# A change to a kernel

A Trainium2 kernel in raw Bass. Each change is traced through the code before it is run; then its result is given, and at the end why.

## The inputs

From the reference program:

~~~python
D_MODEL = 2048
BATCH = 1
SEQ = 256
DEPTH = 2
GRID_W = 64
CTX_LEN = 256
EPS = 1e-6
HEAD_DIM = 128
A_WIDTH = D_MODEL // 2
A_CH = 128
A_GROUPS = A_WIDTH // A_CH
CHUNK = 128
B_HEADS = (D_MODEL // 2) // HEAD_DIM
B_KV_HEADS = max(1, B_HEADS // 4)
B_GROUP = B_HEADS // B_KV_HEADS
B_Q_W = B_HEADS * HEAD_DIM
B_KV_W = B_KV_HEADS * HEAD_DIM
Q_BLOCK = 128
ROPE_THETA = 10000.0
AXIS_DIM = HEAD_DIM // 2
AB_SPLITS = (A_WIDTH, 2 * A_WIDTH, 3 * A_WIDTH, 3 * A_WIDTH + B_Q_W,
             3 * A_WIDTH + B_Q_W + B_KV_W, 3 * A_WIDTH + B_Q_W + 2 * B_KV_W)
AB_IN_W = 3 * A_WIDTH + 2 * B_Q_W + 2 * B_KV_W
AB_OUT_W = A_WIDTH + B_Q_W
DN_K_HEADS = D_MODEL // HEAD_DIM
DN_V_HEADS = 2 * DN_K_HEADS
DN_K_W = DN_K_HEADS * HEAD_DIM
DN_V_W = DN_V_HEADS * HEAD_DIM
DN_QKV_W = 2 * DN_K_W + DN_V_W
DN_IN_W = DN_QKV_W + DN_V_W + 4 * DN_V_HEADS
DN_CHUNK = 64
CONV_K = 5
kernel_name = 'hybrid_prefix_gmlp_gqa_gdn'
F32 = jnp.float32
_drawn_inputs = setup_inputs
def setup_inputs(seed: int = 0) -> dict:
    key = jax.random.key(seed)
    ks = jax.random.split(key, 20)
    n_even = (DEPTH + 1) // 2
    n_odd = DEPTH // 2
    def nrm(k, shape, scale):
        return jax.random.normal(k, shape, F32) * scale
    dt = jnp.exp(jax.random.uniform(ks[16], (n_odd, 2, DN_V_HEADS), F32,
                                    math.log(1e-3), math.log(1e-1)))
    return {
        'x': nrm(ks[0], (BATCH, SEQ, D_MODEL), 1.0),
        'c': nrm(ks[1], (BATCH, D_MODEL), 1.0),
        'ctx': nrm(ks[2], (BATCH, CTX_LEN, D_MODEL), 1.0),
        'c_ctx': nrm(ks[3], (D_MODEL,), 1.0),
        'norm_w': 1.0 + nrm(ks[4], (DEPTH, D_MODEL), 0.02),
        'ada_w': nrm(ks[5], (DEPTH, D_MODEL, 3 * D_MODEL), 0.5 * D_MODEL ** -0.5),
        'ada_b': nrm(ks[6], (DEPTH, 3 * D_MODEL), 0.02),
        'ab_w_in': nrm(ks[7], (n_even, D_MODEL, AB_IN_W), D_MODEL ** -0.5),
        'ab_w_out': nrm(ks[8], (n_even, AB_OUT_W, D_MODEL), AB_OUT_W ** -0.5),
        'sgu_w': nrm(ks[9], (n_even, A_GROUPS, CHUNK, CHUNK), CHUNK ** -0.5),
        'sgu_b': nrm(ks[10], (n_even, A_GROUPS, CHUNK), 0.02),
        'q_norm_w': 1.0 + nrm(ks[11], (n_even, HEAD_DIM), 0.02),
        'k_norm_w': 1.0 + nrm(ks[12], (n_even, HEAD_DIM), 0.02),
        'dn_w_in': nrm(ks[13], (n_odd, D_MODEL, DN_IN_W), D_MODEL ** -0.5),
        'dn_conv_w': nrm(ks[14], (n_odd, CONV_K, DN_QKV_W), CONV_K ** -0.5),
        'dn_a_log': jnp.log(jax.random.uniform(ks[15], (n_odd, 2, DN_V_HEADS), F32, 1.0, 16.0)),
        'dn_dt_bias': dt + jnp.log(-jnp.expm1(-dt)),
        'dn_norm_w': 1.0 + nrm(ks[17], (n_odd, HEAD_DIM), 0.02),
        'dn_w_out': nrm(ks[18], (n_odd, DN_V_W, D_MODEL), DN_V_W ** -0.5),
        'final_norm_w': 1.0 + nrm(ks[19], (D_MODEL,), 0.02),
    }
def setup_inputs(seed=0):
    import zlib
    import numpy as np
    out = dict(_drawn_inputs(seed))
    spreads = {}
    factors = {'norm_w': 7.126,
     'ada_b': 2.78,
     'sgu_b': 8.0,
     'q_norm_w': 8.0,
     'k_norm_w': 8.0,
     'dn_norm_w': 8.0,
     'final_norm_w': 2.912}
    for name, (base, spread) in spreads.items():
        noise = np.random.default_rng([zlib.crc32(name.encode()), seed]).standard_normal(out[name].shape)
        drawn = base * np.exp(spread * noise) if base else spread * noise
        out[name] = jnp.asarray(drawn.astype(out[name].dtype))
    for name, factor in factors.items():
        out[name] = (out[name] * factor).astype(out[name].dtype)
    return out
~~~

## The kernel

This version passes the check below. Parts that the changes do not touch are left out, as marked.

~~~python
from contextlib import ExitStack
import numpy as np
import concourse.bass as bass
from concourse import mybir
F32 = mybir.dt.float32
F32R = mybir.dt.float32r
U8 = mybir.dt.uint8
ALU = mybir.AluOpType
ACT = mybir.ActivationFunctionType
AX = mybir.AxisListType.X
P = 128
D = 2048
KT = D // P
SEG = 256
T = 2 * SEG
NT = T // P
HD = 128
HALF = 8
AW = D // 2
GROUPS = AW // P
QH = (D // 2) // HD
KVH = QH // 4
KH = D // HD
VH = 2 * KH
LEVELS = 7
B = 32
# ... lines 27 to 29 left out
SCALE = HD ** -0.5
RAW = 4
RING = 6
# ... lines 33 to 71 stand in the diff
MIXC = [("ws", GROUPS * P), ("cos", SEG), ("sin", SEG), ("rot", P)]
def offsets(table):
    out, n = {}, 0
# ... lines 75 to 78 left out
SO, NSMALL = offsets(SMALL)
MO, NMIX = offsets(MIXC)
class Chain:
    def __init__(self, eng, sem):
        self.eng, self.sem, self.n = eng, sem, 0
    def link(self, ins):
# ... lines 85 to 91 stand in the diff
            return ctx.enter_context(nc.sbuf_tensor(name, shape, dt))
        used = {}
        def sem(name):
            if name not in used:
                used[name] = ctx.enter_context(nc.semaphore(name))
            return used[name]
        hh = sb("hh", [P, KT * T], F32R)
        hl = sb("hl", [P, KT * T], F32R)
        raw = sb("raw", [P, RAW, HALF * P])
        wh = sb("wh", [P, SPLIT, HALF * P], F32R)
        wl = sb("wl", [P, SPLIT, HALF * P], F32R)
        sm = sb("sm", [P, NSMALL])
        mk = sb("mk", [P, NMASK], U8)
        ones = sb("ones", [P, P])
        mod = sb("mod", [P, 2 * 3 * KT, 2])
        affa = sb("affa", [P, KT, 2])
        eps = sb("eps", [P, 2])
        def smc(name):
            return sm[:, SO[name][0]:SO[name][1]]
        scope = ExitStack()
        count = [0]
        def cut(width, dt=F32):
            count[0] += 1
            return scope.enter_context(nc.sbuf_tensor(f"scratch{count[0]}", [P, width], dt))[:, :]
        ident = smc("ident")
        hhv = hh[:, :].rearrange("p (k t) -> p k t", t=T)
        hlv = hl[:, :].rearrange("p (k t) -> p k t", t=T)
# ... lines 119 to 132 stand in the diff
        n_full = [cut(T), cut(T)]
        n_t = [cut(T), cut(T)]
        def norm_t(layer, k):
            return xres[:, k % 8, :] if layer else n_t[k % 2]
        def norm_full(layer, k):
# ... lines 138 to 144 stand in the diff
        vva = cut(KVH * T)
        a_sq = cut(T)
# ... lines 147 to 175 left out
        PFall, VNall, SRall = [cut(NT * T) for _ in range(3)]
# ... lines 177 to 188 left out
        acc = [cut(T), cut(T)]
# ... lines 190 to 206 left out
        def col(kind, h, t, u):
            n = kind * 16 + t * 4 + u
            return ckb[h % 2][:, n:n + 1]
        def coef(kind, h, t):
            n = kind * 16 + t * 4
            return cfb[h % 2][:, n:n + 4].rearrange("p (u o) -> p u o", o=1).to_broadcast([P, 4, P])
# ... lines 213 to 218 left out
        def over4(ap):
            return ap.rearrange("p (o n) -> p o n", o=1).to_broadcast([P, 4, P])
        def each_v(ap):
            return ap.rearrange("p (d o n) -> p d o n", o=1, n=P).to_broadcast([P, 2, 2, P])
# ... lines 223 to 226 left out
        def first(dr, half):
            return 2 * half + dr
        def last(dr, half):
            return 2 * half + 1 - dr
        def halfs(n):
            return slice(2 * n * B, 2 * (n + 1) * B)
# ... lines 233 to 238 left out
        pb = [ctx.enter_context(nc.psum_tensor(f"bank{i}", [P, T], F32)) for i in range(8)]
        PA, PB = pb[0], pb[1]
        base_bank = [pb[2 + g][:, :].rearrange("p (m s n) -> p m s n", s=2, n=B) for g in range(2)]
# ... lines 242 to 259 stand in the diff
                eng.wait_ge(sem("front_done"), h - SPLIT + 1)
            eng.activation(fh[h % SPLIT], ring[ring_slot("half", h)], ACT.Copy).then_inc(sem("front_hi"), 1)
        def front_split_lo(eng, h):
            eng.wait_ge(sem("front_hi"), h + 1)
            eng.tensor_tensor(fl[h % SPLIT], ring[ring_slot("half", h)], fh[h % SPLIT].bitcast(F32), ALU.subtract)\
               .then_inc(sem("front_lo"), 1)
# ... lines 266 to 284 left out
        def wait_lo(eng, s):
            o = s - NDELTA
            if lo_by_dve(s):
                eng.wait_ge(sem("rear_lo_dve"), o // 2 + 1)
            else:
                eng.wait_ge(sem("rear_lo"), s + 1 if o < 0 else NDELTA + o // 2 + 1)
        def rear_load(eng, s, src):
            if s >= RAW:
                wait_lo(eng, s - RAW)
            eng.dma_start(raw[:, s % RAW, :], src).then_inc(sem(f"rear_in{s % RAW}"), 16)
        def rear_split_hi(eng, s):
            eng.wait_ge(sem(f"rear_in{s % RAW}"), (s // RAW + 1) * 16)
            o = s - NDELTA
            if o >= 5:
                eng.wait_ge(sem("rear_done"), s - 4)
            elif o >= SPLIT:
                eng.wait_ge(sem("ylo_ready"), KH)
            elif s >= SPLIT:
                eng.wait_ge(sem("rear_done"), s - SPLIT + 1)
            eng.activation(buffers(s)[0], raw[:, s % RAW, :], ACT.Copy).then_inc(sem("rear_hi"), 1)
        def rear_split_lo(eng, s):
            eng.wait_ge(sem("rear_hi"), s + 1)
            eng.tensor_tensor(buffers(s)[1], raw[:, s % RAW, :], buffers(s)[0].bitcast(F32), ALU.subtract)\
               .then_inc(sem("rear_lo_dve" if lo_by_dve(s) else "rear_lo"), 1)
        @block.sync
        def _(sp):
            sp.dma_start(sm[:, :], small).then_inc(sem("small_in"), 16)
            sp.dma_start(mbuf, xT).then_inc(sem("x_in"), 16)
# ... lines 313 to 320 stand in the diff
            for a in range(NEARLY):
                ada_loads(a, 0, 8)
                for h in SOONER.get(a, ()):
                    half_loads(w_in0, 0, h, h + 1)
            half_loads(w_in0, 0, 3, RING)
# ... lines 326 to 347 stand in the diff
            sp.wait_ge(sem("x1_ready"), 2 * KT)
            sp.dma_start(keep_x1, xv[:, :, SEG:T]).then_inc(sem("x1_kept"), 16)
            for s in range(2, 10):
                rear_load(sp, s, w_in1[s, :, :])
            def grow_load(h):
                if h >= 2:
                    sp.wait_ge(sem("w6_made"), h - 1)
                sp.dma_start(CTb[h % 2], keep_g[h:h + 1, :].to_broadcast([P, NT * T])).then_inc(sem(f"grow_in{h % 2}"), 16)
            def y_store(h):
                sp.wait_ge(sem("ylo_ready"), h + 1)
                sp.dma_start(keep_y[0, h, :, :], yh.bitcast(F32)).then_inc(sem("y_kept"), 16)
                sp.dma_start(keep_y[1, h, :, :], yl.bitcast(F32)).then_inc(sem("y_kept"), 16)
            sp.wait_ge(sem("gt_copied"), 1)
            for t in range(NT):
                for dr in range(2):
                    p0 = (t % 2) * 2 * VH + dr * VH
                    dst = keep_g.rearrange("i (t d v n) -> i t d v n", t=NT, d=2, v=2)[:, t, dr, :, :]
# ... lines 365 to 367 left out
            for i in range(KH):
                base = 10 + 12 * i
                if i < KH - 1:
                    rear_load(sp, base, w_in1[base, :, :])
                    rear_load(sp, base + 1, w_in1[base + 1, :, :])
                    grow_load(i + 1)
                    for s in range(base + 2, base + 8):
                        rear_load(sp, s, w_in1[s, :, :])
                    if i:
                        y_store(i - 1)
                    for s in range(base + 8, base + 12):
                        rear_load(sp, s, w_in1[s, :, :])
# ... lines 380 to 387 left out
            for h in range(KH - 1):
                back = sem("g_kept" if h < KH // 2 else "y_back")
                sp.dma_start(hh[:, h * T:(h + 1) * T].bitcast(F32), keep_y[0, h, :, :]).then_inc(back, 16)
                sp.dma_start(hl[:, h * T:(h + 1) * T].bitcast(F32), keep_y[1, h, :, :]).then_inc(back, 16)
            sp.wait_ge(sem("ylo_ready"), KH)
            sp.wait_ge(sem("x1_kept"), 16)
            sp.dma_start(x1, keep_x1).then_inc(sem("x1_back"), 16)
# ... lines 395 to 408 left out
        def _(pe):
            def ada(a, first, last, bank):
                for e in range(first, last):
                    ring_wait(pe, "mod", 8 * a + e)
                    unit = ring[ring_slot("mod", 8 * a + e)]
                    for b in range(2):
                        k = 2 * e + b
                        q = 32 * (k % 4)
                        done = pe.matmul(bank[q:q + 32, :], silc[:, 32 * k:32 * k + 32], unit[:, b * T:(b + 1) * T],
                                         start=(k < 4), stop=(k >= KT - 4))
                    done.then_inc(sem("ada_done"), 1)
            def ada_sum(a, bank):
                pe.wait_ge(sem("rows_ready"), a + 1)
                for m in range(4):
                    done = pe.matmul(bank[:, 2 * m:2 * m + 2], mrow[a % 2][:, m * P:(m + 1) * P], smc("pick"),
                                     start=True, stop=True)
                done.then_inc(sem("ada_summed"), 1)
# ... lines 426 to 428 left out
            def front_half(h, ps, first, last, ready=None, part=None):
                pe.wait_ge(sem("front_lo"), h + 1)
                w, r = fh[h % SPLIT], fl[h % SPLIT]
                for k in range(HALF):
                    kk = (h % 2 if part is None else part) * HALF + k
                    if ready:
                        pe.wait_ge(sem(ready), kk + 1)
                    pe.matmul(ps, w[:, k * P:(k + 1) * P], hhv[:, kk, :], start=first and k == 0, stop=False)
                    pe.matmul(ps, w[:, k * P:(k + 1) * P], hlv[:, kk, :], start=False, stop=False)
                    done = pe.matmul(ps, r[:, k * P:(k + 1) * P], hhv[:, kk, :], start=False,
                                     stop=last and k == HALF - 1)
                done.then_inc(sem("front_done"), 1)
            def front_tile(h, ps, ready=None):
                front_half(h, ps, True, False, ready)
                front_half(h + 1, ps, False, True, ready)
# ... lines 444 to 446 left out
            for a in range(NEARLY):
                if a >= 2:
                    pe.wait_ge(sem("mod_added"), a - 1)
# ... lines 450 to 471 left out
            def vv_turn(g):
                pe.wait_ge(sem("kv_copied"), KVH + g + 1)
# ... lines 474 to 477 left out
            front_half(2, pb[0][:, :], False, True, "h_lo", 1)
            front_half(3, pb[1][:, :], False, True, None, 1)
            pe.wait_ge(sem("mod_added"), NEARLY)
# ... lines 481 to 488 left out
            def attend(n):
                kv = n // (GROUPS // KVH)
# ... lines 491 to 493 left out
                for s in range(2):
                    pe.matmul(pb[7][:, 0:SEG], vva[:, kv * T + s * P:kv * T + (s + 1) * P],
                              a_pt[:, s * SEG:(s + 1) * SEG], start=(s == 0), stop=(s == 1))
                for s in range(NT):
                    done = pe.matmul(pb[7][:, SEG:T], vva[:, kv * T + s * P:kv * T + (s + 1) * P],
# ... lines 499 to 505 stand in the diff
                if n:
# ... lines 507 to 526 stand in the diff
                if n:
                    pe.wait_ge(sem("a_merged"), n)
                else:
                    pe.wait_ge(sem("vv_ready"), KVH)
# ... lines 531 to 540 stand in the diff
                    done = pe.matmul(dst, a_q[:, t * P:(t + 1) * P],
                                     kTa[:, kv * T:kv * T + (SEG if t < 2 else T)], start=True, stop=True)
                done.then_inc(sem("scored"), 1)
                pe.wait_ge(sem("vn_ready"), n + 1)
                for t in range(NT):
                    done = pe.matmul(pb[5][:, t * P:(t + 1) * P], a_vn[:, t * P:(t + 1) * P],
# ... lines 547 to 555 stand in the diff
                        done = pe.transpose(pb[6][:, s * SEG + t * P:s * SEG + (t + 1) * P],
                                            a_p[:, t * SEG + s * P:t * SEG + (s + 1) * P], ident)
# ... lines 558 to 565 left out
            attend(GROUPS - 1)
            for t in range(KT):
                if t >= 4:
                    pe.wait_ge(sem("x1_ready"), 2 * (t - 3))
                front_tile(HOUT + 2 * t, pb[OBANK[t % 4]][:, :], "merged_lo" if t == 0 else None)
            square_sum(1)
            def products(s, k0, k1, ps, t0, t1, first, last, ready=None):
                w, r = buffers(s)
                for k in range(k0, k1):
                    kk = (s % 2) * HALF + k
                    if ready:
                        pe.wait_ge(sem(ready), KT + kk + 1)
                    pe.matmul(ps, w[:, k * P:(k + 1) * P], hhv[:, kk, t0:t1], start=first and k == k0, stop=False)
# ... lines 579 to 581 left out
                if k1 == HALF:
# ... lines 583 to 960 left out
        def _(act):
# ... lines 962 to 984 left out
            def ada_rows(a, bank):
                act.wait_ge(sem("ada_done"), 8 * (a + 1))
                if a >= 2:
                    act.wait_ge(sem("ada_summed"), a - 1)
                act.activation(mrow[a % 2], bank[:, :], ACT.Copy).then_inc(sem("rows_ready"), 1)
            act.wait_ge(sem("small_in"), 16)
            act.wait_ge(sem("consts"), 4)
            act.activation(silc.rearrange("p (k n) -> p k n", n=32)[:, :, 0:2],
                           smc("cond").rearrange("p (k n) -> p k n", n=2), ACT.Silu).then_inc(sem("sil_ready"), 1)
# ... lines 994 to 1027 left out
            def k_root(g):
# ... lines 1029 to 1031 left out
                act.activation(a_rinv, pb[3 - g][:, :], ACT.Sqrt, scale=1.0 / HD, bias=eps[:, 0:1])\
# ... lines 1033 to 1044 left out
            front_split_hi(act, HMIX)
            front_split_hi(act, HMIX + 1)
            kv_copy(3)
            def pt_copy(n):
                for s, bank in enumerate((6, 3, 4)):
# ... lines 1050 to 1052 left out
                    act.activation(a_pt[:, s * T:(s + 1) * T], pb[bank][:, :], ACT.Copy).then_inc(sem("pt_copied"), 1)
            def gb_silu(n):
                act.wait_ge(sem("front_done"), HMIX + 10 * n + 10)
# ... lines 1056 to 1063 stand in the diff
                    pt_copy(n - 1)
                else:
                    for g in range(KVH):
# ... lines 1067 to 1074 left out
                else:
                    act.wait_ge(sem("k_summed"), KVH)
# ... lines 1077 to 1079 left out
                front_split_hi(act, h + 5)
                act.wait_ge(sem("front_done"), h + 4)
# ... lines 1082 to 1088 stand in the diff
                   .then_inc(sem("q_root"), 1)
                front_split_hi(act, h + 6)
                front_split_hi(act, h + 7)
                front_split_hi(act, h + 8)
                act.wait_ge(sem("v_var"), n + 1)
                act.activation(a_col[:, 8:12], a_col[:, 4:8], ACT.Sqrt, scale=1.0 / P, bias=eps[:, 1:2])\
                   .then_inc(sem("v_root"), 1)
                front_split_hi(act, h + 9)
                act.wait_ge(sem("front_done"), h + 8)
# ... lines 1098 to 1104 stand in the diff
                for t in range(NT):
                    src = pb[6][:, t * SEG:(t + 1) * SEG] if t < 2 else pb[1 + t][:, :]
                    dst = a_p[:, t * SEG:(t + 1) * SEG] if t < 2 else a_p[:, T + (t - 2) * T:T + (t - 1) * T]
                    act.activation(dst, src, ACT.Exp, bias=a_col[:, 20 + t:21 + t], scale=SCALE,
# ... lines 1109 to 1111 left out
            gb_silu(GROUPS - 1)
            pt_copy(GROUPS - 1)
            act.wait_ge(sem("front_done"), HOUT)
            act.wait_ge(sem("a_merged"), GROUPS)
            for k in range(KT):
                if k >= GROUPS:
                    act.wait_ge(sem("b_merged"), k - GROUPS + 1)
                act.activation(hhv[:, k, :], xv[:, k, :], ACT.Copy).then_inc(sem("merged_hi"), 1)
            for t in range(KT):
                for h in range(HOUT + 2 * t + 2, min(HOUT + 2 * t + 4, NHALF0)):
# ... lines 1122 to 1142 left out
            act.activation(b_t[3], b_t[2], ACT.Ln, bias=1.0).then_inc(sem("soft_ready"), 1)
# ... lines 1144 to 1166 left out
            def silu_k(h):
                act.wait_ge(sem("k_conv"), h + 1)
                act.activation(kT[h % 2], acc[0], ACT.Silu).then_inc(sem("k_silu"), 1)
            def silu_q(h):
                act.wait_ge(sem("q_conv"), h + 1)
                ch.link(act.activation(qT[h % 2], acc[1][:, 0:SEG], ACT.Silu))
                act.activation(acc[1][:, SEG:T], qT[h % 2], ACT.Square).then_inc(sem("dq_squared"), 1)
            def silu_v(h, v):
                act.wait_ge(sem("v_conv"), 2 * h + v + 1)
                act.activation(acc[v], acc[v], ACT.Silu).then_inc(sem("v_silu"), 1)
            def silu_z(h, bank):
# ... lines 1178 to 1180 left out
                act.activation(zs, bank[:, :], ACT.Silu).then_inc(sem("z_silu"), 1)
# ... lines 1182 to 1342 left out
        def _(dve):
# ... lines 1344 to 1347 left out
            dve.memset(silc, 0.0).then_inc(sem("consts"), 1)
            dve.wait_ge(sem("small_in"), 16)
            def ada_add(a, bank):
                tile = BLOCKS[a] * 4
                bias = sm[:, SO["ada_b"][0] + tile:SO["ada_b"][0] + tile + 4]
                dve.wait_ge(sem("ada_summed"), a + 1)
                dve.tensor_tensor(mod[:, tile:tile + 4, :], bank[:, 0:8].rearrange("p (n c) -> p n c", c=2),
                                  bias.rearrange("p (n o) -> p n o", o=1).to_broadcast([P, 4, 2]), ALU.add)\
                   .then_inc(sem("mod_added"), 1)
            def affine(layer, k0, k1, added):
                m = layer * 3 * KT + KT
                nw = sm[:, SO["norm_w"][0] + layer * KT + k0:SO["norm_w"][0] + layer * KT + k1]
                dve.wait_ge(sem("mod_added"), added)
                dve.scalar_tensor_tensor(out=affa[:, k0:k1, :], in0=mod[:, m + k0:m + k1, :], scalar=1.0,
                                         in1=nw.rearrange("p (k o) -> p k o", o=1).to_broadcast([P, k1 - k0, 2]),
                                         op0=ALU.add, op1=ALU.mult).then_inc(sem("aff_ready"), 1)
# ... lines 1364 to 1366 left out
            def norm_scale(layer, k):
# ... lines 1368 to 1371 left out
                if layer:
# ... lines 1373 to 1376 left out
                    ins = dve.tensor_scalar(norm_full(1, k)[:, SEG:T], norm_t(1, k)[:, SEG:T], affa[:, k, 1:2],
                                            mod[:, m, 1:2], ALU.mult, ALU.add)
# ... lines 1379 to 1383 left out
            ada_add(0, pb[2])
            for p in range(4):
                for a in range(max(1, 2 * p), 2 * p + 2):
                    ada_add(a, pb[2 + a % 2])
# ... lines 1388 to 1390 left out
                for k in range(4 * p, 4 * p + 4):
                    norm_scale(0, k)
# ... lines 1393 to 1398 stand in the diff
                dve.scalar_tensor_tensor(out=dst, in0=dst, scalar=w, in1=a_rinv, op0=ALU.mult, op1=ALU.mult)\
                   .then_inc(sem(done), 1)
            def rope(dst, turned, value, done):
# ... lines 1402 to 1404 left out
                dve.tensor_tensor(dst, dst, a_rot, ALU.add).then_inc(sem(done), 1)
            dve.wait_ge(sem("mix_in"), 32)
            for g in range(KVH):
                head_norm(kTa[:, g * T:(g + 1) * T], smc("k_w"), "k_root", g + 1, "k_normed")
            for g in range(KVH):
                dve.wait_ge(sem("k_normed"), g + 1)
                rope(kTa[:, g * T + SEG:(g + 1) * T], "k_rotated", g + 1, "k_ready")
            def b_merge(n):
# ... lines 1413 to 1425 stand in the diff
                if n:
                    dve.wait_ge(sem("mixed"), n)
# ... lines 1428 to 1431 left out
                mean = a_col[:, 12:16].rearrange("p (t o) -> p t o", o=1).to_broadcast([P, NT, P])
# ... lines 1433 to 1435 left out
                   .then_inc(sem("v_var"), 1)
                dve.wait_ge(sem("v_root"), n + 1)
# ... lines 1438 to 1443 stand in the diff
                dve.reduce_max(a_col[:, 28:30], pb[6][:, :].rearrange("p (t s) -> p t s", s=SEG), axis=AX)
                dve.reduce_max(a_col[:, 30:31], pb[3][:, :], axis=AX)
# ... lines 1446 to 1450 left out
                rep = sgub[:, n * P:(n + 1) * P].rearrange("p (o n) -> p o n", o=1).to_broadcast([P, NT, P])
                ch.link(dve.tensor_tensor(xv[:, n, :].rearrange("p (t n) -> p t n", n=P),
                                          pb[5][:, :].rearrange("p (t n) -> p t n", n=P), rep, ALU.add))
                dve.tensor_tensor(xv[:, n, :], xv[:, n, :], a_ug, ALU.mult).then_inc(sem("a_merged"), 1)
                dve.wait_ge(sem("exp_done"), 4 * (n + 1))
                ch.link(dve.reciprocal(a_col[:, 32:36], a_col[:, 24:28]))
# ... lines 1457 to 1463 stand in the diff
                   .then_inc(sem("merged_lo"), 1)
            dve.wait_ge(sem("front_done"), HOUT)
            for k in range(4):
                merged_lo(k)
            b_merge(GROUPS - 1)
# ... lines 1469 to 1474 stand in the diff
                    sl = slice(s * SEG, (s + 1) * SEG)
# ... lines 1476 to 1481 stand in the diff
            for k in range(KT):
                norm_scale(1, k)
# ... lines 1484 to 1486 left out
            for t in range(NT):
                for dr in range(2):
                    o = (2 * t + dr) * VH
                    dve.tensor_tensor(b_t[0][:, o:o + VH], ba[:, chunk(t, dr), dr, 1, :], dtb[:, dr, :], ALU.add)
# ... lines 1491 to 1496 left out
            ch.link(dve.tensor_tensor(b_t[3], b_t[3], b_t[0], ALU.add))
# ... lines 1498 to 1504 left out
            def flat(kind):
                return colv[:, kind * 8:kind * 8 + 8, :].rearrange("p r h -> p (r h)")
            def conv_tap(dst, src, h, n, width, j):
                o3 = dst.rearrange("p (s t) -> p s t", t=SEG)
                i3 = src.rearrange("p (s t) -> p s t", t=SEG)
                k = (2, 0, 1, 3, 4)[j]
                w0 = SO["conv_w"][0] + h * 20 + n * 5 + k
                tap = sm[:, w0:w0 + 1]
                if j == 0:
                    ch.link(dve.tensor_scalar(dst, src, tap, None, ALU.mult))
# ... lines 1515 to 1548 left out
            def coefficients(h):
# ... lines 1550 to 1552 left out
                for kind, src in enumerate((BETA, BEKD)):
# ... lines 1554 to 1556 left out
                    for b in range(2):
                        for dr in range(2):
                            by = pv[:, :, b if dr == 0 else 1 - b].rearrange("p (a o) -> p a o", o=1)\
                                .to_broadcast([P, 2, 2])
                            last = dve.tensor_tensor(dst[:, :, b, dr, :], cv[:, :, b, dr, :], by, ALU.mult)
# ... lines 1562 to 1564 left out
            SMALL = mk[:, 6 * P:].rearrange("p (l o u n) -> p l o u n", o=1, u=4, n=B)
# ... lines 1566 to 1568 left out
            def read_kk(h):
# ... lines 1570 to 1574 left out
                for b in range(2):
                    for dr in range(2):
                        m = STRICT[:, dr:dr + 1, :].to_broadcast([P, 2, P])
                        last = dve.tensor_tensor(out5[:, :, b, dr, :], in4[:, :, b if dr == 0 else 1 - b, :], m, ALU.mult)
                last.then_inc(sem("kk_read"), 1)
            def read_kq(h):
                dve.wait_ge(sem("kq_made"), h + 1)
                dve.tensor_scalar(epsq[h % 2], PA[:, SEG:SEG + NT], EPS * HD, EPS * EPS * HD, ALU.mult, ALU.add)
                for t in range(2):
                    for dr in range(2):
                        c = t if dr == 0 else 1 - t
                        last = dve.tensor_tensor(KQM[:, (2 * t + dr) * P:(2 * t + dr + 1) * P],
# ... lines 1587 to 1593 left out
            def outputs(h):
                dve.wait_ge(sem("o_copied"), h + 1)
                for tt in range(2):
                    for v in range(2):
                        o = (2 * tt + v) * P
                        last = dve.scalar_tensor_tensor(
# ... lines 1600 to 1602 left out
                for tt in range(2):
                    for v in range(2):
                        o = (2 * tt + v) * P
                        last = dve.scalar_tensor_tensor(
# ... lines 1607 to 1609 left out
            def root_argument(h):
                dve.wait_ge(sem("so_ready"), h + 1)
                dve.scalar_tensor_tensor(out=rin, in0=so, scalar=1.0 / HD, in1=epsq[h % 2], op0=ALU.mult,
                                         op1=ALU.add).then_inc(sem("rin_ready"), 1)
            def gate(h):
# ... lines 1615 to 1617 left out
                for n in range(4):
                    ns = slice(n * P, (n + 1) * P)
                    last = dve.scalar_tensor_tensor(out=yb[:, ns], in0=ob[:, ns], scalar=o_rstd[:, n:n + 1],
# ... lines 1621 to 1669 left out
            def scan_r(i, t):
                dve.wait_ge(sem("ks_made"), 3 * i + t)
                for u in range(4):
                    c = chunk(t, u // 2)
                    last = dve.scalar_tensor_tensor(
# ... lines 1675 to 1683 left out
            def scan_s(i, t):
# ... lines 1685 to 1689 left out
                for u in range(4):
                    us = slice(u * P, (u + 1) * P)
                    last = dve.scalar_tensor_tensor(out=SR[t][:, us], in0=SR[t - 1][:, us], scalar=col(GL, i, t, u),
# ... lines 1693 to 1784 left out
            for t in range(KT):
# ... lines 1786 to 1788 left out
                dve.scalar_tensor_tensor(out=x1[:, t, :], in0=(pb[2 + t % 2] if t else PA)[:, 0:SEG],
                                         scalar=mod[:, 5 * KT + t, 1:2], in1=x1[:, t, :],
                                         op0=ALU.mult, op1=ALU.add).then_inc(sem("x2_ready"), 1)
# ... lines 1792 to 1799 left out
        def _(pool):
            def add_squares(layer, k):
# ... lines 1802 to 1805 left out
                pool.tensor_tensor(n_acc, n_acc, n_sq[k % 2], ALU.add).then_inc(sem("n_added"), 1)
# ... lines 1807 to 1881 left out
            def add_final(k):
# ... lines 1883 to 1885 left out
                pool.tensor_tensor(f_acc, f_acc, f_sq[k % 2], ALU.add).then_inc(sem("n_added"), 1)
# ... lines 1887 to 1896 left out
def halves(w):
    rows, cols = w.shape
    parts = rows // (HALF * P)
# ... lines 1900 to 1907 stand in the diff
def tokens_last(a):
    return a.T.reshape(KT, P, -1).transpose(1, 0, 2).reshape(P, -1)
def columns(v):
    return np.asarray(v).reshape(-1, P).T
def constants():
    r = np.arange(P)
    ident = np.eye(P, dtype=np.float32)
    tri = np.concatenate([r[:, None] <= r[None, :], r[:, None] >= r[None, :]], 1).astype(np.float32)
# ... lines 1916 to 1918 left out
    def turned(l):
        return np.tile(np.concatenate([l[:B, :B], l[:B, :B], l[:B, :B].T, l[:B, :B].T], 1), (P // B, 1))
    masks = np.concatenate([m for l in lo[5:] for m in (l, l.T)] + [strict.T, strict] + [turned(l) for l in lo[:5]], 1).astype(np.uint8)
    level0 = turned(lo[0].T).astype(np.float32)
    axis = HD // 2
    row = np.repeat(np.arange(SEG // 64), 64).astype(np.float32)
    colm = np.tile(np.arange(64), SEG // 64).astype(np.float32)
    freqs = (np.float32(10000.0) ** (-np.arange(0, axis, 2, dtype=np.float32) / np.float32(axis))).astype(np.float32)
    ang = np.concatenate([row[:, None] * freqs, row[:, None] * freqs, colm[:, None] * freqs, colm[:, None] * freqs], 1)
    rot = np.zeros((P, P), np.float32)
# ... lines 1929 to 1932 left out
    return ident, tri, masks, level0, np.cos(ang).T.astype(np.float32), np.sin(ang).T.astype(np.float32), rot
def kernel(x, c, ctx, c_ctx, norm_w, ada_w, ada_b, ab_w_in, ab_w_out, sgu_w, sgu_b, q_norm_w, k_norm_w,
# ... lines 1935 to 1937 left out
    c_all = lambda *a: np.ascontiguousarray(np.concatenate(a, 1))
    ident, tri, masks, level0, cos, sin, rot = constants()
    xT = tokens_last(np.concatenate([ctx[0], x[0]], 0))
    cond = np.stack([columns(c_ctx), columns(c[0])], 2).reshape(P, 2 * KT)
    def spread(a):
        return np.broadcast_to(np.asarray(a).reshape(1, -1), (P, np.asarray(a).size))
    conv = np.asarray(dn_conv_w[0]).T.reshape(-1, P, 5)
    order = [t for h in range(KH) for t in (KH + h, h, 2 * KH + 2 * h, 2 * KH + 2 * h + 1)]
    conv = conv[order].transpose(1, 0, 2).reshape(P, -1)
    pick = (np.arange(P)[:, None] % 32 == np.arange(2)[None, :]).astype(np.float32)
    small = c_all(cond, columns(ada_b.reshape(-1)), columns(norm_w.reshape(-1)), columns(final_norm_w),
                  columns(q_norm_w[0]), columns(k_norm_w[0]), columns(dn_norm_w[0]), conv,
                  spread(dn_dt_bias[0]), spread(dn_a_log[0]), ident, tri, pick, level0)
    mixc = c_all(np.asarray(sgu_w[0]).transpose(2, 0, 1).reshape(P, -1), cos, sin, rot)
    h0 = halves(np.asarray(ab_w_in[0]))
    tiles0 = [32, 33, 34, 35] + [t for g in range(GROUPS) for t in (24 + g, 8 + g, g, 16 + g, 36 + g)]
    order0 = [2 * t + b for t in tiles0 for b in range(2)]
    order0[1:3] = order0[2:0:-1]
    h0 = h0[order0]
    w1 = np.asarray(dn_w_in[0])
    h1 = halves(w1[:, np.r_[0:8 * D // 2, 6 * D:6 * D + P]]).reshape(-1, 2, P, HALF * P)
    z1 = quarters(w1[:, 4 * D:6 * D])
    kqv = [h1[[h if h else KH, KH + h if h else 0, 2 * KH + 2 * h, 2 * KH + 2 * h + 1]].reshape(8, P, HALF * P) for h in range(KH)]
    stream = [h1[4 * KH], kqv[0]]
# ... lines 1962 to 1969 stand in the diff
    arrays = {k: np.ascontiguousarray(v) for k, v in arrays.items()}
    nc = bacc.Bacc("TRN2", target_bir_lowering=False, num_devices=1)
    args = {k: nc.dram_tensor(k, v.shape, mybir.dt.from_np(v.dtype), kind="ExternalInput").ap()
            for k, v in arrays.items()}
    y = nc.dram_tensor("y", (KT, P, SEG), F32, kind="ExternalOutput").ap()
    keep = nc.dram_tensor("keep_x1", (P, KT, SEG), F32).ap()
    keep_g = nc.dram_tensor("keep_g", (KH, NT * T), F32).ap()
    keep_y = nc.dram_tensor("keep_y", (2, KH, P, T), F32).ap()
    build(nc, out=y, keep_x1=keep, keep_g=keep_g, keep_y=keep_y, **args)
    r = run_bass_kernel_spmd(nc, [arrays], core_ids=[0])
    return r.results[0]["y"].reshape(D, SEG).T.reshape(1, SEG, D)
~~~

## The check

Each version is built for the chip and then run in the instruction-level simulator with its race detector on. The run must end, and the outputs must be finite and agree with the reference within bounds. A version can fail by a data race, a semaphore race, a deadlock, NaN or inf, wrong values, a read of memory that it has not written, or a refusal by the build. The simulator fills memory that was never written with NaN and refuses most reads of bytes that still belong to an earlier tile.

## Change 1, to the kernel above

~~~diff
--- before.py
+++ after.py
@@ -33,39 +33,35 @@
 SPLIT = 3
 MODBLK = 12
 EARLY = [0, 4, 1, 5, 2, 6, 3, 7]
-LATE = [8, 9, 10, 11] + list(range(MODBLK, 2 * MODBLK))
-BLOCKS = EARLY + LATE
+BLOCKS = EARLY
 SOONER = {5: (0, 1), 6: (2,)}
+LATE = list(range(2 * KT, 6 * KT))
+UNITS = [(tile, b) for b in range(2) for tile in LATE]
+NLATE = len(LATE)
+GAPS = [(4, 1, 3, 3)] * 5 + [(4, 1, 3, 1), (4, 1, 3, 3), (4, 1, 3, 0)]
+PERTILE = 3
 NHALF0 = 4 * KVH + 10 * GROUPS + 2 * KT
 def front_places():
-    place, n = {}, 0
-    def half(h):
-        nonlocal n
-        place["half", h] = n
-        n += 1
-    def eighths(a, first, last):
-        nonlocal n
-        for e in range(first, last):
-            place["mod", 8 * a + e] = n
-            n += 1
+    order = []
     for a in range(len(EARLY)):
-        eighths(a, 0, 8)
-        for h in SOONER.get(a, ()):
-            half(h)
-    for h in range(3, 4 * KVH):
-        half(h)
-    for g in range(GROUPS):
-        h0, a = 4 * KVH + 10 * g, len(EARLY) + 2 * g
-        for t in range(5):
-            half(h0 + 2 * t)
-            half(h0 + 2 * t + 1)
-            if t < 4:
-                eighths(a + t // 2, 4 * (t % 2), 4 * (t % 2) + 4)
-    for h in range(4 * KVH + 10 * GROUPS, NHALF0):
-        half(h)
-    return place
-PLACE = front_places()
-AT = {n: what for what, n in PLACE.items()}
+        order += [("mod", 8 * a + e) for e in range(8)]
+        order += [("half", h) for h in SOONER.get(a, ())]
+    slots = {what: n % RING for n, what in enumerate(order)}
+    for h in range(3, NHALF0):
+        order.append(("half", h))
+        slots["half", h] = h % RAW
+    for u in range(len(UNITS)):
+        order.append(("unit", u))
+        slots["unit", u] = RAW + u % (RING - RAW)
+    previous, nth, last, count = {}, {}, {}, {}
+    for what in order:
+        slot = slots[what]
+        previous[what] = last.get(slot)
+        count[slot] = count.get(slot, 0) + 1
+        nth[what] = count[slot]
+        last[slot] = what
+    return slots, previous, nth
+SLOT, PREVIOUS, NTH = front_places()
 SMALL = [("cond", 2 * KT), ("ada_b", 2 * 3 * KT), ("norm_w", 2 * KT), ("final_w", KT), ("q_w", 1), ("k_w", 1),
          ("o_w", 1), ("conv_w", KH * 4 * 5), ("dt_bias", 2 * VH), ("a_log", 2 * VH), ("ident", P), ("tri", 2 * P),
          ("pick", 2), ("level0", P)]
@@ -85,7 +81,7 @@
         ins.then_inc(self.sem, 1)
         self.n += 1
         self.eng.wait_ge(self.sem, self.n)
-def build(nc, xT, w_ada, w_in0, w_out0, w_in1, w_out1, small, mixc, sgu_b, masks, out, keep_x1, keep_g, keep_y):
+def build(nc, xT, w_ada, w_late, cond_row, w_in0, w_out0, w_in1, w_out1, small, mixc, sgu_b, masks, out, keep_x1, keep_g, keep_y):
     ctx = ExitStack()
     with ctx:
         def sb(name, shape, dt=F32):
@@ -119,14 +115,16 @@
         hhy = hh[:, :].rearrange("p (k t) -> p k t", t=SEG)
         hly = hl[:, :].rearrange("p (k t) -> p k t", t=SEG)
         def front_room():
-            return [cut(HALF * P) for _ in range(RING - RAW)], cut(KT * 32), [cut(T), cut(T)]
+            return [cut(HALF * P) for _ in range(RING - RAW)], cut(2 * HALF * P).rearrange("p (c k) -> p c k", c=2)
         mbuf = cut(KT * T)
         xv = mbuf.rearrange("p (k t) -> p k t", t=T)
-        more_raw, silc, mrow = front_room()
+        more_raw, crow = front_room()
         ring = [raw[:, s, :] for s in range(RAW)] + more_raw
         fh = [wh[:, s, :] for s in range(SPLIT)]
         fl = [wl[:, s, :] for s in range(SPLIT)]
-        xres = cut(KT * T).rearrange("p (k t) -> p k t", t=T)
+        xroom = cut(KT * T)
+        xres = xroom.rearrange("p (k t) -> p k t", t=T)
+        silc, mrow = xroom[:, 0:KT * 32], [xroom[:, KT * 32 + n * T:KT * 32 + (n + 1) * T] for n in range(2)]
         n_sq = [cut(T), cut(T)]
         n_acc = cut(T)
         n_rinv = cut(T)
@@ -138,7 +136,7 @@
             return xres[:, 8 + k % 8, :] if layer else n_full[k % 2]
         scope.close()
         cut(KT * T)
-        front_room()
+        crow = front_room()[1]
         mc = cut(NMIX)
         sgub = cut(GROUPS * P)
         kTa = cut(KVH * T)
@@ -242,18 +240,18 @@
         block = ctx.enter_context(nc.Block())
         HMIX, HOUT = 4 * KVH, 4 * KVH + 10 * GROUPS
         NEARLY = len(EARLY)
+        NMIXED = sum(map(sum, GAPS))
         OBANK = [0, 1, 3, 4]
         def ring_slot(kind, i):
-            return PLACE[kind, i] % RING
+            return SLOT[kind, i]
         def ring_load(eng, kind, i, src):
-            n = PLACE[kind, i]
-            if n >= RING:
-                was, w = AT[n - RING]
-                eng.wait_ge(sem("ada_done") if was == "mod" else sem("front_lo"), w + 1)
-            eng.dma_start(ring[n % RING], src).then_inc(sem(f"ring_in{n % RING}"), 16)
+            if PREVIOUS[kind, i]:
+                was, w = PREVIOUS[kind, i]
+                eng.wait_ge(sem({"mod": "ada_done", "half": "front_lo", "unit": "late_done"}[was]), w + 1)
+            slot = SLOT[kind, i]
+            eng.dma_start(ring[slot], src).then_inc(sem(f"ring_in{slot}"), 16)
         def ring_wait(eng, kind, i):
-            n = PLACE[kind, i]
-            eng.wait_ge(sem(f"ring_in{n % RING}"), (n // RING + 1) * 16)
+            eng.wait_ge(sem(f"ring_in{SLOT[kind, i]}"), NTH[kind, i] * 16)
         def front_split_hi(eng, h):
             ring_wait(eng, "half", h)
             if h >= SPLIT:
@@ -313,8 +311,7 @@
             sp.dma_start(mk[:, :], masks).then_inc(sem("masks_in"), 16)
             def ada_loads(a, first, last):
                 for e in range(first, last):
-                    ring_load(sp, "mod", 8 * a + e, w_ada[BLOCKS[a] // MODBLK,
-                                                          BLOCKS[a] % MODBLK, e, :, :])
+                    ring_load(sp, "mod", 8 * a + e, w_ada[BLOCKS[a], e, :, :])
             def half_loads(w, h0, first, last):
                 for h in range(first, last):
                     ring_load(sp, "half", h, w[h - h0, :, :])
@@ -326,22 +323,39 @@
             sp.wait_ge(sem("h_lo"), KT)
             sp.dma_start(mc, mixc).then_inc(sem("mix_in"), 16)
             sp.dma_start(sgub, sgu_b[0:1, :].to_broadcast([P, GROUPS * P])).then_inc(sem("mix_in"), 16)
+            sp.dma_start(crow, cond_row[0:1, :, 0:HALF * P].to_broadcast([P, 2, HALF * P])).then_inc(sem("crow_in"), 16)
+            def unit_loads(first, last):
+                for u in range(first, last):
+                    tile, b = UNITS[u]
+                    ring_load(sp, "unit", u, w_late[tile - LATE[0], b, :, :])
             half_loads(w_in0, 0, RING, HMIX)
+            unit_loads(0, 2)
+            u = 2
             for n in range(GROUPS):
-                h, a = HMIX + 10 * n, NEARLY + 2 * n
-                half_loads(w_in0, 0, h, h + 2)
-                ada_loads(a, 0, 4)
-                half_loads(w_in0, 0, h + 2, h + 4)
-                ada_loads(a, 4, 8)
-                half_loads(w_in0, 0, h + 4, h + 6)
-                ada_loads(a + 1, 0, 4)
-                half_loads(w_in0, 0, h + 6, h + 8)
-                ada_loads(a + 1, 4, 8)
-                half_loads(w_in0, 0, h + 8, h + 10)
+                h = HMIX + 10 * n
+                for j in range(10):
+                    half_loads(w_in0, 0, h + j, h + j + 1)
+                    if n == 6 and j == 6:
+                        sp.wait_ge(sem("late_done"), NLATE)
+                        sp.dma_start(crow, cond_row[0:1, :, HALF * P:].to_broadcast([P, 2, HALF * P]))\
+                          .then_inc(sem("crow_in"), 16)
+                    steps = {1: 1, 3: 1, 6: 4, 7: 1, 8: 2, 9: 2} if n == 6 else {1: 1, 3: 3, 6: 2, 7: 1, 8: 2, 9: 2}
+                    some = 0 if n == 0 and j < 6 else steps.get(j, 0)
+                    some = min(some, NMIXED - u)
+                    unit_loads(u, u + some)
+                    u += some
+            unit_loads(u, NMIXED)
             half_loads(w_out0, HOUT, HOUT, HOUT + 4)
+            unit_loads(NMIXED, NMIXED + 2)
             sp.wait_ge(sem("merged_lo"), KT)
             sp.dma_start(xres, xT.rearrange("p (k t) -> p k t", t=T)).then_inc(sem("xres_in"), 16)
-            half_loads(w_out0, HOUT, HOUT + 4, NHALF0)
+            u = NMIXED + 2
+            for t in range(2, KT):
+                half_loads(w_out0, HOUT, HOUT + 2 * t, HOUT + 2 * t + 2)
+                some = min(PERTILE, len(UNITS) - u)
+                unit_loads(u, u + some)
+                u += some
+            unit_loads(u, len(UNITS))
             sp.wait_ge(sem("front_lo"), NHALF0)
             for s in range(2):
                 rear_load(sp, s, w_in1[s, :, :])
@@ -499,7 +513,7 @@
                                      a_pt[:, (2 + s) * SEG:(3 + s) * SEG], start=(s == 0), stop=(s == NT - 1))
                 done.then_inc(sem("attended"), 1)
             for n in range(GROUPS):
-                h, a, kv = HMIX + 10 * n, NEARLY + 2 * n, n // (GROUPS // KVH)
+                h, kv = HMIX + 10 * n, n // (GROUPS // KVH)
                 if n:
                     pe.wait_ge(sem("ug_ready"), n)
                 front_tile(h, pb[0][:, :])
@@ -507,20 +521,15 @@
                     attend(n - 1)
                 else:
                     vv_turn(1)
-                pe.wait_ge(sem("mod_added"), a)
                 if n == 0:
                     pe.wait_ge(sem("k_root"), KVH)
-                ada(a, 0, 4, pb[2])
-                if n:
+                else:
                     pe.wait_ge(sem("gb_read"), n)
                 front_tile(h + 2, pb[1][:, :])
-                ada(a, 4, 8, pb[2])
                 pe.wait_ge(sem("q_squared"), n + 1)
                 pe.matmul(pb[3][:, :], ones[:, :], a_sq, start=True, stop=True).then_inc(sem("q_summed"), 1)
                 pe.wait_ge(sem("q_copied"), n + 1)
-                front_half(h + 4, pb[0][:, :], True, False)
-                ada_sum(a, pb[2])
-                front_half(h + 5, pb[0][:, :], False, True)
+                front_tile(h + 4, pb[0][:, :])
                 pe.wait_ge(sem("q_normed"), n + 1)
                 pe.matmul(pb[4][:, 0:SEG], ROT, a_q[:, SEG:T], start=True, stop=True).then_inc(sem("q_rotated"), 1)
                 pe.wait_ge(sem("v_copied"), n + 1)
@@ -531,10 +540,7 @@
                 for t in range(NT):
                     done = pe.transpose(pb[5][:, t * P:(t + 1) * P], a_vT[:, t * P:(t + 1) * P], ident)
                 done.then_inc(sem("v_turned"), 1)
-                pe.wait_ge(sem("mod_added"), a + 1)
-                ada(a + 1, 0, 4, pb[2])
                 front_tile(h + 6, pb[1][:, :])
-                ada(a + 1, 4, 8, pb[2])
                 pe.wait_ge(sem("q_ready"), n + 1)
                 for t in range(NT):
                     dst = pb[6][:, t * SEG:(t + 1) * SEG] if t < 2 else pb[1 + t][:, :]
@@ -547,9 +553,7 @@
                                      mc[:, n * P:(n + 1) * P], start=True, stop=True)
                 done.then_inc(sem("mixed"), 1)
                 pe.wait_ge(sem("ga_read"), n + 1)
-                front_half(h + 8, pb[1][:, :], True, False)
-                ada_sum(a + 1, pb[2])
-                front_half(h + 9, pb[1][:, :], False, True)
+                front_tile(h + 8, pb[1][:, :])
                 pe.wait_ge(sem("p_ready"), 4 * (n + 1))
                 for t in range(2):
                     for s in range(2):
@@ -1056,8 +1060,12 @@
                 if n:
                     act.wait_ge(sem("b_merged"), n)
                 act.activation(a_gb, pb[1][:, :], ACT.Silu).then_inc(sem("gb_read"), 1)
+            def cond_silu(b):
+                act.wait_ge(sem("crow_in"), 16 * (b + 1))
+                act.activation(crow, crow, ACT.Silu).then_inc(sem("crow_ready"), 1)
+            cond_silu(0)
             for n in range(GROUPS):
-                h, a = HMIX + 10 * n, NEARLY + 2 * n
+                h = HMIX + 10 * n
                 front_split_hi(act, h + 2)
                 if n:
                     gb_silu(n - 1)
@@ -1082,7 +1090,8 @@
                 if n:
                     act.wait_ge(sem("v_turned"), n)
                 act.activation(a_vT, pb[1][:, :], ACT.Copy).then_inc(sem("v_copied"), 1)
-                ada_rows(a, pb[2])
+                if n == 6:
+                    cond_silu(1)
                 act.wait_ge(sem("q_summed"), n + 1)
                 act.wait_ge(sem("q_normed" if n else "k_normed"), n if n else KVH)
                 act.activation(a_rinv, pb[3][:, :], ACT.Sqrt, scale=1.0 / HD, bias=eps[:, 0:1])\
@@ -1098,7 +1107,6 @@
                 if n:
                     act.wait_ge(sem("ug_ready"), n)
                 act.activation(a_ga, pb[1][:, :], ACT.Silu).then_inc(sem("ga_read"), 1)
-                ada_rows(a + 1, pb[2])
                 act.wait_ge(sem("max_ready"), n + 1)
                 if n:
                     act.wait_ge(sem("p_turned"), 3 * n)
@@ -1393,6 +1401,28 @@
                     if k > 4 * p:
                         norm_lo(k - 1)
                 norm_lo(4 * p + 3)
+            def late(u):
+                tile, b = UNITS[u]
+                ring_wait(dve, "unit", u)
+                dve.wait_ge(sem("crow_ready"), b + 1)
+                if b:
+                    dve.wait_ge(sem("late_done"), u - NLATE + 1)
+                unit = ring[ring_slot("unit", u)]
+                both = tile < 5 * KT
+                bias = sm[:, SO["ada_b"][0] + tile:SO["ada_b"][0] + tile + 1]
+                for j in range(2):
+                    js = slice(j * T, (j + 1) * T)
+                    if j:
+                        dve.wait_ge(sem("late_half"), u + 1)
+                    elif u:
+                        dve.wait_ge(sem("late_done"), u)
+                    for c in range(0 if both else 1, 2):
+                        acc = mod[:, tile, c:c + 1]
+                        done = dve.tensor_tensor_reduce(unit[:, js] if c else pb[2][:, :], unit[:, js], crow[:, c, js], 1.0,
+                                                        acc if b or j else bias, ALU.mult, ALU.add, acc)
+                    if j == 0:
+                        done.then_inc(sem("late_half"), 1)
+                done.then_inc(sem("late_done"), 1)
             def head_norm(dst, w, rooted, value, done):
                 dve.wait_ge(sem(rooted), value)
                 ch.link(dve.reciprocal(a_rinv, a_rinv))
@@ -1413,13 +1443,17 @@
                 dve.wait_ge(sem("gb_read"), n + 1)
                 dve.wait_ge(sem("attended"), n + 1)
                 dve.tensor_tensor(xv[:, GROUPS + n, :], pb[7][:, :], a_gb, ALU.mult).then_inc(sem("b_merged"), 1)
+            unit = iter(range(len(UNITS)))
+            def lates(n):
+                for _ in range(n):
+                    late(next(unit))
             for n in range(GROUPS):
-                a = NEARLY + 2 * n
                 if n:
                     b_merge(n - 1)
+                lates(GAPS[n][0])
                 dve.wait_ge(sem("q_copied"), n + 1)
                 head_norm(a_q, smc("q_w"), "q_root", n + 1, "q_normed")
-                ada_add(a, pb[2])
+                lates(GAPS[n][1])
                 dve.wait_ge(sem("q_normed"), n + 1)
                 rope(a_q[:, SEG:T], "q_rotated", n + 1, "q_ready")
                 dve.wait_ge(sem("v_turned"), n + 1)
@@ -1438,6 +1472,7 @@
                 ch.link(dve.reciprocal(a_col[:, 16:20], a_col[:, 8:12]))
                 rstd = a_col[:, 16:20].rearrange("p (t o) -> p t o", o=1).to_broadcast([P, NT, P])
                 dve.tensor_tensor(vn3, vn3, rstd, ALU.mult).then_inc(sem("vn_ready"), 1)
+                lates(GAPS[n][2])
                 dve.wait_ge(sem("ga_read"), n + 1)
                 dve.tensor_tensor(a_ug, pb[0][:, :], a_ga, ALU.mult).then_inc(sem("ug_ready"), 1)
                 dve.wait_ge(sem("scored"), n + 1)
@@ -1457,7 +1492,7 @@
                 for t in range(NT):
                     pr = a_p[:, t * SEG:(t + 1) * SEG] if t < 2 else a_p[:, T + (t - 2) * T:T + (t - 1) * T]
                     dve.tensor_scalar(pr, pr, a_col[:, 32 + t:33 + t], None, ALU.mult).then_inc(sem("p_ready"), 1)
-                ada_add(a + 1, pb[2])
+                lates(GAPS[n][3])
             def merged_lo(k):
                 dve.wait_ge(sem("merged_hi"), k + 1)
                 dve.tensor_tensor(hlv[:, k, :], xv[:, k, :], hhv[:, k, :].bitcast(F32), ALU.subtract)\
@@ -1469,6 +1504,7 @@
             for k in range(4, KT):
                 merged_lo(k)
             dve.wait_ge(sem("xres_in"), 16)
+            dve.wait_ge(sem("late_done"), NLATE + KT)
             for t in range(KT):
                 dve.wait_ge(sem("front_done"), HOUT + 2 * t + 2)
                 for s in range(2):
@@ -1476,6 +1512,8 @@
                     dve.scalar_tensor_tensor(out=xv[:, t, sl], in0=pb[OBANK[t % 4]][:, sl],
                                              scalar=mod[:, 2 * KT + t, s:s + 1], in1=xres[:, t, sl],
                                              op0=ALU.mult, op1=ALU.add).then_inc(sem("x1_ready"), 1)
+                lates(min(PERTILE, len(UNITS) - NMIXED - PERTILE * t))
+            dve.wait_ge(sem("late_done"), len(UNITS))
             affine(1, 0, KT, len(BLOCKS))
             dve.wait_ge(sem("x1_ready"), 2 * KT)
             norm_inverse(1)
@@ -1900,8 +1938,8 @@
     t = w.reshape(parts, HALF, P, cols // P, P).transpose(3, 0, 2, 1, 4)
     return t.reshape(cols // P * parts, P, HALF * P)
 def eighths(w):
-    t = w.reshape(KT // 2, 2, P, MODBLK, T).transpose(3, 0, 2, 1, 4)
-    return t.reshape(MODBLK, KT // 2, P, 2 * T)
+    t = w.reshape(KT // 2, 2, P, -1, T).transpose(3, 0, 2, 1, 4)
+    return t.reshape(-1, KT // 2, P, 2 * T)
 def quarters(w):
     t = w.reshape(4, 4, P, -1, SEG).transpose(3, 0, 2, 1, 4)
     return t.reshape(-1, 4, P, 4 * SEG)
@@ -1962,8 +2000,11 @@
     for h in range(KH):
         stream += kqv[h + 1:h + 2] + [z1[h]]
     h1 = np.concatenate(stream, 0)
+    late = np.concatenate([np.asarray(ada_w[0])[:, 2 * D:], np.asarray(ada_w[1])], 1).T
+    late = late.reshape(NLATE, P, 2, HALF * P).transpose(0, 2, 1, 3)
     arrays = {
-        "xT": xT, "w_ada": np.stack([eighths(np.asarray(ada_w[l])) for l in range(2)]), "w_in0": h0,
+        "xT": xT, "w_ada": eighths(np.asarray(ada_w[0])[:, :2 * D]), "w_late": late, "w_in0": h0,
+        "cond_row": np.stack([np.asarray(c_ctx), np.asarray(c[0])]).reshape(1, 2, D),
         "w_out0": halves(np.asarray(ab_w_out[0])), "w_in1": h1, "w_out1": halves(np.asarray(dn_w_out[0])),
         "small": small, "mixc": mixc, "sgu_b": np.asarray(sgu_b[0]).reshape(1, -1), "masks": masks,
     }
~~~

### Trace

1. Hunks in order.
 - Tables: `BLOCKS = EARLY` (8 blocks). `UNITS` holds 64 tiles × 2 halves = 128. `GAPS` and `PERTILE` pace DVE. Ring slots come from `SLOT/PREVIOUS/NTH`.
 - `build` gains `w_late` and `cond_row`.
 - `front_room` now holds two ring slots and `crow` [P,2,1024]. `silc` and `mrow` move into `xroom`.
 - `ring_load`/`ring_wait` use the tables and the new semaphore `late_done`.
 - sync: `w_ada` index, a `crow` DMA (`crow_in`), `unit_loads` between half loads.
 - PE: late `ada`/`ada_sum` on `pb[2]` and their `mod_added` waits removed.
 - ACT: `ada_rows` removed, `cond_silu(0)` and `cond_silu(1)` added (`crow_ready`).
 - DVE: `late(u)` writes `mod`, the unit in place and `pb[2]`, with `late_half` and `late_done`. `ada_add` leaves the loop. Two waits on `late_done` added.
 - Host: `eighths` and the arrays.

2. Host arithmetic. `ada_w[0][:, 2*D:]` has D columns and `ada_w[1]` has 3D, so the transpose is [8192, 2048]. Reshape (64,128,2,1024) and transpose give [64,2,128,1024], so `w_late[tile - LATE[0], b]` puts output channels on partitions and input half b along the row. Tile 32 is layer 0's gate and tile 48 starts layer 1, as `ada_b` is laid out. `eighths` on [2048,4096] gives [8,8,128,1024], and `w_ada[BLOCKS[a], e]` has BLOCKS 0..7. Shapes agree.

3. Are the right columns formed? `both = tile < 5*KT` gives two columns for tiles 32..79. Tiles 80..95 get only c=1, and the final update reads `mod[:, 5*KT + t, 1:2]`. The start value is `bias` only for b=0, j=0, and `acc` afterwards. Each of the four 512-wide pieces is added once.

4. Read-after-write on `acc`. The Trainium skill warns in its VectorE page that the drain does not protect a `[P,1]` result used as the next scalar. Piece j=1 waits `late_half >= u+1`, set by the last j=0 op; the next unit waits `late_done >= u`; for b=1 `u - NLATE + 1` is weaker still. DVE is a strict FIFO, so the c=1 increment also covers c=0. The in-place unit write by c=1 follows c=0's read of the same bytes on that engine. Closed by those waits.

5. Operands: unit, crow, scalar and accumulator are fp32 in SBUF at partition 0, so both tensor inputs start in one quadrant. The discard output is fp32 in one whole PSUM bank, [P,512]. Nothing printed forbids it.

6. Who else is in `pb[2]`? `k_root` reads `pb[3 - g]`, so `pb[2]` for g=1. DVE passes `head_norm(..., "k_root", g + 1, ...)` for g=1 before any `late`. Could a `kv_copy` still read it? `late(0)` waits `crow_ready >= 1`, and `cond_silu(0)` stands behind `kv_copy(3)` on ACT. In the group loop PE uses banks 0, 1, 3, 4, 5, 6, 7, and output uses `OBANK = [0, 1, 3, 4]`. `square_sum`'s bank is left out; it needs the last `x1` tile, and step 11 shows no late unit follows that.

7. `silc` and `mrow` now share bytes with `mc` and its neighbours of the second scope. The `mc` DMA follows `sp.wait_ge(sem("h_lo"), KT)`. That needs all 8 blocks added, hence the last `ada_sum` and every `silc` read. `xres` arrives after `merged_lo`. `crow` keeps its address in both scopes, since the cuts before it are equal. Growth is 512 words, 2 KiB; the total cannot be formed.

8. Ring tables. The early list has 67 entries, n%6. Half 3 goes to slot 3, after entry 63 (mod 60); half 4 to slot 0, after entry 66 (mod 63); units 0 and 1 to slots 4 and 5, after mods 61 and 62. Later halves cycle over 0..3 and units over 4, 5. Each slot is issued on sync in table order, with a wait for the previous user, so no two loads of a slot share its count. The unit's reload waits `late_done >= u-1`, after the in-place write.

9. Deadlock in the group loop: sync issues in order and may block on DVE.
 - n=0: units 0, 1 are loaded early. Units 2, 3 follow half h+6, which needs the split of h+2, which needs only the kv halves. So lates 0..3 finish. Unit 4 needs late 2. Unit 6 needs late 4, behind `q_root`, which needs halves up to h+5. Half h+8 precedes unit 5, so `v_root` is reachable and lates 5..7 run; unit 7 needs late 5.
 - End of n=0: late 10 needs unit 10, behind half h'+3, which needs the low split of h+9; its ACT part precedes `ga_read`.
 - n=1, middle: start u=9, end u=20. Lates 11..14 need units 13, 14 at j=6, after half h+6. Unit 17 needs late 15. The same order holds, 11 units a trip.

10. The crow change at n=6. DVE has done 55+9 = 64 units; sync enters with u=64 and loads units 64 and 65. At j=6 it waits `late_done >= 64` and reloads `crow`, all reads being done. DVE blocks in late 64 on `crow_ready >= 2`. Does ACT reach `cond_silu(1)` without DVE going further? Its printed predecessors need `front_done h+4` and `v_turned` of the previous group. PE gets there through `attend(5)` and `gb_read`. DVE's `b_merge(5)` is already ahead. So it opens. Then unit 70 needs late 68 (after `q_root`), unit 72 needs late 70 (after `v_root`, half h+8 loaded), and unit 74 needs late 72, at the end of the trip. Half h' of n=7 waits behind unit 74. The printed exponentials do not need that half; the place of its split is left out. n=7: units 75..82; unit 82 needs late 80, half h+8 before it. Total 83 = `NMIXED`.

11. Output phase. The `x1` loop waits `late_done >= 80`, and 83 are issued; that covers tiles 32..47 in both halves. Sync trip t=2 loads units 85..87, needing lates 83..85, which DVE runs after output tile 0. In general trip t needs lates of tile t-2, whose halves are loaded. Last: unit 127 needs late 125, run after tile 14. Units per tile: 3×15 = 45 = 128-83, and t=15 gives zero. `late_done >= 128` precedes `affine(1, ...)`, whose `mod_added` wait is now 8, and 8 blocks are added.

12. Rear loads use only `raw` slots, which only halves now occupy, behind `front_lo >= NHALF0`. Rear scratch writes stand behind layer 1's norm, hence behind the last late read.

13. Weighing: no fault found. The riskiest access is the in-place reload of `crow`, closed by `sp.wait_ge(sem("late_done"), NLATE)` and `crow_ready`. Next is the DVE write of `pb[2]`, closed by `crow_ready` behind ACT's kv work. Remaining doubt is in the unseen split positions, the space total, and the builder's handling of `tensor_tensor_reduce`. The forecast is a pass.

Verdict before the run: it passes the check (chance of passing: 79 in 100).

### Result

The version passed the check. It also gave the right result on a Trainium2 chip.

## Why change 1 passed

A near version failed with a data race:

~~~text
RaceCondition: Single-core race (core 0)
WRITE(bank2) without proper synchronization with prior op WRITE(bank2) which is DVE instruction #60, but this WRITE is only synchronized with DVE instructions through #58.
Prior Instruction I-24252 : DVE TENSOR_TENSOR_REDUCE wait:S[crow_ready]>=1 out=[dt.float32@bank2_set:[[512, 128], [1, 512]], dt.float32@mod_set+64:[[192, 128], [1, 1]]] in=[dt.float32@scratch2_set:[[1024, 128], [1, 512]], dt.float32@scratch19_set:[[2048, 128], [1, 512]], dt.float32@sm_set+64:[[1141, 128], [1, 1]], 1] isa_opcode=174 verify=True op_name=TENSOR_TENSOR_REDUCE rd1_en=True subdim=0 shape=CustomDveShape.TTSS imm2=0.0 row=1 perf_max=0 stateful=False 
[cut]
~~~

From that version to this one (the hunks that bear on the fault; 3 others are left out):

~~~diff
--- before.py
+++ after.py
@@ -1408,13 +1409,16 @@
                     dve.wait_ge(sem("late_done"), u - NLATE + 1)
                 unit = ring[ring_slot("unit", u)]
+                both = tile < 5 * KT
+                bias = sm[:, SO["ada_b"][0] + tile:SO["ada_b"][0] + tile + 1]
                 for j in range(2):
                     js = slice(j * T, (j + 1) * T)
                     if j:
                         dve.wait_ge(sem("late_half"), u + 1)
-                    for c in range(1 if tile >= 5 * KT else 0, 2):
+                    elif u:
+                        dve.wait_ge(sem("late_done"), u)
+                    for c in range(0 if both else 1, 2):
                         acc = mod[:, tile, c:c + 1]
-                        bias = sm[:, SO["ada_b"][0] + tile:SO["ada_b"][0] + tile + 1]
-                        done = dve.tensor_tensor_reduce(pb[2][:, :], unit[:, js], crow[:, c, js], 1.0, acc if b or j else bias,
-                                                        ALU.mult, ALU.add, acc)
+                        done = dve.tensor_tensor_reduce(unit[:, js] if c else pb[2][:, :], unit[:, js], crow[:, c, js], 1.0,
+                                                        acc if b or j else bias, ALU.mult, ALU.add, acc)
                     if j == 0:
                         done.then_inc(sem("late_half"), 1)
~~~

The place most exposed is the discarded product in `late`. The near version sent every `tensor_tensor_reduce` output to `pb[2][:, :]`. Its message names DVE instruction #60, writing bank2 and `mod_set+64` with `sm_set+64` as the start value. That is unit 0's first piece with c=0: tile 32, column 0, `bias`. The later write is cut from the message. It is likely the c=1 operation of the same piece, which follows with no wait and was ordered only through #58.

The rule comes from the message: two DVE writes of the same bytes of a bank need a wait or an explicit drain between them, queue order alone not sufficing.

This version writes `unit[:, js] if c else pb[2][:, :]`, so each piece writes the bank at most once. Piece 1 waits `late_half` at `u + 1`. The new `elif u:` wait on `late_done` at `u` orders the next unit's bank write after the previous unit's; the near version waited there only for b=1, and at `u - NLATE + 1`. Tiles from `5 * KT` have only c=1 and leave the bank alone.

The in-place c=1 write replaces bytes that c=0 has just read, a write after a read with no semaphore between them. The check accepted that. The chip run gave the right result.

The trace in hindsight. The forecast was right. Step 4 decided it by listing the `late_half` and `late_done` waits, but it applied them to `acc` and the unit only. For the unit its "Closed by those waits" is false: between c=0's read and c=1's in-place write of one piece there is no wait, only queue order. Step 5's "The discard output is fp32 in one whole PSUM bank" holds for c=0 alone; the c=1 product goes to the unit in SBUF. Steps 6 and 13 credit `pb[2]` to `crow_ready`, which orders it against other engines; two DVE writes of that bank were never tested.

Step 7 is false in "share bytes with `mc` and its neighbours": `silc` and `mrow` take 512 + 1024 = 1536 words and `mc` has 1664, so they overlap `mc` alone.

Steps 6, 9 and 10 leaned in part on left-out lines. The pass settles for the checker the unseen split positions, the space total, and the legality of `tensor_tensor_reduce`.

To carry over. When operations on one engine (TensorE's matmuls on one row tile apart) are given a throwaway output, check each pair of successive writes to the same bytes of it for a wait or an explicit drain, just as for the accumulator, including the pair inside one loop trip and the pair across trips.
